# Two-layer retention and gated-MLP trunk over prompt and sample tokens

A Trainium2 kernel in Tile, and a series of changes to it. Each change is traced through the code, then its result is given.

The kernel streams weight matrices in pieces of four k-tiles: the sync queue loads a `raw` tile, ScalarE writes its rounded half `whi`, VectorE the remainder `wlo`, and TensorE forms three products per k-tile and 128-column half with `mm3`. A job is one 256-column output block made of `NPC` = 4 pieces. After the last piece of each job but the final one its evacuation generator is started, and one `tick()` per piece moves every active generator to its next yield, so yields fix where the code of retention, spatial gating and normalisation falls between the matmuls. Token-major copies go through DRAM tiles `zd`, written by `write_blocks` and read back by `read_blocks`. Tags with one to five slots hold the intermediates; waits for data and for slots are generated from the order in which the code touches each tile.

## The inputs

The reference program's inputs, by name, type and shape:

~~~text
x_prompt: float32 [1, 256, 2048]
x_sample: float32 [1, 32, 2048]
state_ret: float32 [2, 1, 8, 128, 256]
norm_g: float32 [2, 2048]
w_in: float32 [2, 2048, 16384]
ws: float32 [2, 8, 128, 128]
ws_b: float32 [2, 8, 128]
ln_g: float32 [2, 2048]
ln_b: float32 [2, 2048]
w_ret_out: float32 [2, 2048, 2048]
w_mlp_out: float32 [2, 2048, 2048]
w_o: float32 [2, 2048, 2048]
final_g: float32 [2048]
~~~

## The kernel

This version passes the check below.

~~~python
from contextlib import ExitStack
import numpy as np
import concourse.bass as bass
import concourse.tile as tile
from concourse import mybir
from concourse._compat import with_exitstack
F32 = mybir.dt.float32
F32R = mybir.dt.float32r
I32 = mybir.dt.int32
AF = mybir.ActivationFunctionType
ALU = mybir.AluOpType
P = 128
DM = 2048
DEPTH = 2
TP = 256
TS = 32
T = TP + TS
PAST = 128
NK = DM // P
NPR = DM // 256
H = 8
DK = 128
EPS = 1e-6
BLK = (0, 128, 160)
TOK = ((0, 128), (1, 128), (2, 32))
Q0, K0, V0, GR0, U0, VM0, GM0, AR0, AM0 = 0, 4, 8, 16, 24, 32, 40, 48, 56
W_RET, W_MLP, W_O = 64, 72, 80
NPAIRS = 88
KP = 4
NPC = NK // KP
LOOK = 3
WARM = 10
RAW = 4
@with_exitstack
def trunk(ctx: ExitStack, tc: tile.TileContext, a, o):
    nc = tc.nc
    V, S, PE = nc.vector, nc.scalar, nc.tensor
    sb = ctx.enter_context(tc.tile_pool(name="sb", bufs=1))
    psw = ctx.enter_context(tc.tile_pool(name="psw", bufs=2, space=bass.MemoryType.PSUM))
    psx = ctx.enter_context(tc.tile_pool(name="psx", bufs=4, space=bass.MemoryType.PSUM))
    dr = ctx.enter_context(tc.tile_pool(name="dr", bufs=1, space=bass.MemoryType.DRAM))
    ctx.enter_context(tc.manual_schedule())
    def st(shape, tag, dt=F32, bufs=1):
        return sb.tile(shape, dt, tag=tag, name=tag, bufs=bufs)
    def aux():
        return psx.tile([P, 512], F32, tag="aux", name="aux")
    xs = dr.tile([P, NK, T], F32, name="xs", tag="xs")
    ident = st([P, P], "ident")
    ones = st([P, 4], "ones")
    cos = st([P, T], "cos")
    sin = st([P, T], "sin")
    kdec = st([P, H, 3], "kdec")
    qdec = st([P, H, TS], "qdec")
    ng = st([P, DEPTH, NK], "ng")
    fg = st([P, NK], "fg")
    zero = st([P, P], "wsr", bufs=2)
    qdh = [st([P, P], f"qdh{i}", F32R) for i in range(2)]
    qdl = [st([P, P], f"qdl{i}", F32R) for i in range(2)]
    w2s = [st([P, P], f"w2s{i}", F32R) for i in range(2)]
    mvl = st([P, 3, 2], "mvl")
    rst = st([P, 3], "rstok")
    def load(dst, src):
        nc.sync.dma_start(out=dst, in_=src)
    def rsqrt(src, n, tag):
        v = st([P, n], tag + "v", bufs=2)
        V.tensor_scalar(out=v, in0=src, scalar1=EPS, scalar2=None, op0=ALU.add)
        return newton(v, n, tag)
    def newton(v, n, tag, wide=None):
        y = st([P, n], tag + "y", bufs=2)
        t = st([P, n], tag + "t", bufs=2)
        V.tensor_scalar(out=t.bitcast(I32), in0=v.bitcast(I32), scalar1=1, scalar2=None,
                        op0=ALU.logical_shift_right)
        V.tensor_scalar(out=y.bitcast(I32), in0=t.bitcast(I32), scalar1=-1, scalar2=0x5F3759DF,
                        op0=ALU.mult, op1=ALU.add)
        for i in range(3):
            V.scalar_tensor_tensor(out=t, in0=y, scalar=-0.5, in1=y, op0=ALU.mult, op1=ALU.mult)
            V.tensor_tensor(out=t, in0=t, in1=v, op=ALU.mult)
            if i == 2 and wide is not None:
                shape = [P, n, wide.shape[2]]
                V.scalar_tensor_tensor(out=wide, in0=t.unsqueeze(2).to_broadcast(shape), scalar=1.5,
                                       in1=y.unsqueeze(2).to_broadcast(shape), op0=ALU.add, op1=ALU.mult)
                return wide
            V.scalar_tensor_tensor(out=y, in0=t, scalar=1.5, in1=y, op0=ALU.add, op1=ALU.mult)
        return y
    def to_hi(src, hi):
        S.copy(out=hi, in_=src)
    def to_lo(src, hi, lo):
        V.tensor_tensor(out=lo, in0=src, in1=hi.bitcast(F32), op=ALU.subtract)
    def mm3(out, lh, ll, rh, rl, start=True, stop=True):
        PE.matmul(out, lh, rh, start=start, stop=False)
        PE.matmul(out, lh, rl, start=False, stop=False)
        PE.matmul(out, ll, rh, start=False, stop=stop)
    HALF = slice(64, 128)
    ODD = (slice(32, 64), slice(96, 128))
    def fourfold(x):
        z4 = st([P, 2, P], "z4")
        S.copy(out=z4.rearrange("p j (r t) -> p j r t", r=4),
               in_=x[:, :, TP:T].unsqueeze(2).to_broadcast([P, 2, 4, TS]))
        return z4
    class Set:
        def __init__(self, phys):
            self.phys = phys
            self.hi, self.lo = [None] * NPR, [None] * NPR
        def alloc(self, c):
            self.hi[c] = st([P, 2, T], f"{self.phys}h{c}", F32R)
            self.lo[c] = st([P, 2, T], f"{self.phys}l{c}", F32R)
            return self.hi[c], self.lo[c]
    state = {}
    def prep_hi(hs, c, x, g):
        hi, lo = hs.alloc(c)
        for jj in range(2):
            kt = 2 * c + jj
            S.activation(out=hi[:, jj], in_=x[:, jj], func=AF.Copy, scale=g[:, kt:kt + 1])
    def prep_lo(hs, c, x, g):
        hi, lo = hs.hi[c], hs.lo[c]
        for jj in range(2):
            kt = 2 * c + jj
            V.scalar_tensor_tensor(out=lo[:, jj], in0=x[:, jj], scalar=g[:, kt:kt + 1],
                                   in1=hi[:, jj].bitcast(F32), op0=ALU.mult, op1=ALU.subtract)
    def add_sq(c, x):
        if c == 0:
            state["acc2"] = st([P, 2, T], "acc2")
            S.activation(out=state["acc2"], in_=x, func=AF.Square)
            yield
        else:
            sq = st([P, 2, T], "z", bufs=3)
            S.activation(out=sq, in_=x, func=AF.Square)
            yield
            V.tensor_tensor(out=state["acc2"], in0=state["acc2"], in1=sq, op=ALU.add)
    def rs_gen(last=None):
        acc = state["acc2"][:, 0]
        parts = [acc]
        if last is None:
            V.tensor_tensor(out=acc, in0=acc, in1=state["acc2"][:, 1], op=ALU.add)
            x4 = st([P, P], "wsr", bufs=2)
            V.tensor_copy(out=x4.rearrange("p (r t) -> p r t", r=4),
                          in_=acc[:, TP:T].unsqueeze(1).to_broadcast([P, 4, TS]))
            yield
            yield
        else:
            parts.append(last)
        p = aux()
        PE.matmul(p[:, 0:3], ident, ones[:, 1:4], start=True, stop=False)
        for n, x in enumerate(parts):
            for b in range(3):
                t = x4 if b == 2 and last is None else x[:, BLK[b]:BLK[b] + P]
                PE.matmul(p[:, b:b + 1], t, ones[:, 0:1],
                          start=False, stop=(n == len(parts) - 1 and b == 2))
        v = st([P, 3], "rsv")
        V.tensor_scalar(out=v, in0=p[:, 0:3], scalar1=1.0 / DM, scalar2=EPS, op0=ALU.mult, op1=ALU.add)
        yb = newton(v, 3, "rs", st([P, 3, P], "z", bufs=3))
        yield
        yield
        p = aux()
        PE.matmul(p[:, 0:128], yb[:, 0], ident, start=True, stop=True)
        PE.matmul(p[:, 128:256], yb[:, 1], ident, start=True, stop=True)
        PE.matmul(p[:, 256:288], yb[:, 2], ident[:, 96:128], start=True, stop=True)
        if last is not None:
            state["rs"] = p[:, 0:T]
        else:
            rs = st([P, T], "rsb")
            S.copy(out=rs, in_=p[:, 0:T])
            S.copy(out=rst, in_=yb[:, :, 0])
            yield
            state["rs"] = rs
            cr, sr = st([P, T], "cosr"), st([P, T], "sinr")
            V.tensor_tensor(out=cr, in0=cos, in1=rs, op=ALU.mult)
            V.tensor_tensor(out=sr, in0=sin, in1=rs, op=ALU.mult)
            state["cr"], state["sr"] = cr, sr
    def bc2(x):
        return x.unsqueeze(1).to_broadcast([P, 2, T])
    def scaled(ps, tag="z", bufs=3):
        z = st([P, 2, T], tag, bufs=bufs)
        V.tensor_tensor(out=z, in0=ps[:, :, 0:T], in1=bc2(state["rs"]), op=ALU.mult)
        return z
    def put_tokens(zt, src):
        V.transpose(out=zt[:, :, 0:8], in_=src[:, :, 0:TP].rearrange("p j (b t) -> p j b t", t=TS))
        V.transpose(out=zt[:, :, 8:12], in_=src[:, :, TP:T].unsqueeze(2).to_broadcast([P, 2, 4, TS]))
    def write_blocks(zt):
        zd = dr.tile([24, 32, 4, 32], F32, name="zd", tag="zd", bufs=3)
        for q in range(4):
            load(zd[:, :, q].rearrange("x t c -> t x c"), zt[32 * q:32 * q + 32])
        return zd
    def read_blocks(zd, dst):
        load(dst, zd.rearrange("(y b) t a c -> (b t) y (a c)", b=4))
    def write_tokens(zt):
        return write_blocks(zt.rearrange("p j b c -> p (j b) c"))
    def read_tokens(zd, dst):
        read_blocks(zd, dst.rearrange("p j b c -> p (j b) c"))
    def halves2(p):
        return p.rearrange("p (j c) -> p j c", j=2)
    def evac_vm(l, c, ps):
        if state.get("vml") != l:
            state["vml"] = l
            state["bst"] = st([P, 3, NPR, 6], "bst")
        bst = state["bst"]
        zt = st([P, 2, 12, TS], "zt")
        put_tokens(zt, ps)
        zd = write_tokens(zt)
        yield
        yield
        if c == 0:
            state["vmt"] = st([P, NPR, 2, 3, P], "vmacc")
        vmt = state["vmt"]
        read_tokens(zd, vmt[:, c])
        yield
        yield
        yield
        while "rs" not in state:
            yield
        for b in range(3):
            S.activation(out=vmt[:, c, :, b], in_=vmt[:, c, :, b], func=AF.Gelu, scale=rst[:, b:b + 1])
        yield
        for b in range(3):
            V.bn_stats(out=bst[:, b, c], in_=vmt[:, c, :, b])
        if c == NPR - 1:
            for b in range(3):
                V.bn_aggr(out=mvl[:, b], in_=bst[:, b].rearrange("p a s -> p (a s)"))
            state["ln"] = rsqrt(mvl[:, :, 1], 3, "ln")
    def load_sgu(l, g):
        if g == NPR:
            return
        lg, lb = st([P, 416], "c0", bufs=2)[:, 0:256], st([P, 256], "c1", bufs=2)
        load(lg, a["ln_g"][l, g].partition_broadcast(P))
        load(lb, a["ln_b"][l, g].partition_broadcast(P))
        bs = st([P, 384], "wh", bufs=2)[:, 0:T]
        load(bs, a["ws_b"][l, g].partition_broadcast(P))
        wr = st([P, P], "wsr", bufs=2)
        load(wr, a["ws"][l, g])
        wq = st([P, TS], "wsq", bufs=2)
        load(wq, a["ws_s"][l, g])
        state["sgu", g] = (lg, lb, bs, wr, wq)
    def sgu_gen(l, g):
        if g == 0:
            load_sgu(l, 0)
        lg, lb, bs, wr, wq = state.pop(("sgu", g))
        while "ln" not in state:
            yield
        if g == 0:
            yield
        vmt, r = state["vmt"], state["ln"]
        if g == NPR - 1:
            state.pop("ln")
        V.memset(wr[64:128, 0:64], 0.0)
        w2 = st([P, 2, P], "wsp", F32R)
        to_hi(wr, w2[:, 0])
        wsk = st([P, TS], "wsk", F32R, bufs=2)
        to_hi(wq, wsk)
        for b in range(3):
            x = vmt[:, g, :, b]
            V.scalar_tensor_tensor(out=x, in0=x, scalar=mvl[:, b, 0:1], in1=halves2(lg),
                                   op0=ALU.subtract, op1=ALU.mult)
            V.scalar_tensor_tensor(out=x, in0=x, scalar=r[:, b:b + 1], in1=halves2(lb),
                                   op0=ALU.mult, op1=ALU.add)
            if b == 0:
                yield
                to_lo(wr, w2[:, 0], w2[:, 1])
                for q in ODD:
                    to_lo(wq[q], wsk[q], wsk[q])
        yield
        vh, vl = st([P, 2, 3, P], "vh", F32R, bufs=2), st([P, 2, 2, P], "vl", F32R, bufs=2)
        to_hi(vmt[:, g], vh)
        load(halves2(o["gv"][l, :, g * 256:g * 256 + 256]), vmt[0:TS, g, :, 2])
        load_sgu(l, g + 1)
        yield
        to_lo(vmt[:, g, :, 0:2], vh[:, :, 0:2], vl)
        to_lo(vmt[HALF, g, :, 2], vh[HALF, :, 2], vh[HALF, :, 2])
        yield
        while ("u", g) not in state:
            yield
        sg = st([P, 2, T], "rqh")
        ps_ = aux()
        for d in range(2):
            p = aux().rearrange("p (b h i) -> p b h i", b=2, h=2)
            for b in range(2):
                PE.matmul(p[:, b], vh[:, d, b], w2, start=True, stop=False)
                PE.matmul(p[:, b, 0], vl[:, d, b], w2[:, 0], start=False, stop=True)
            PE.matmul(ps_[:, d * TS:d * TS + TS], vh[:, d, 2], wsk, start=True, stop=True)
            x = sg[:, d, 0:TP].rearrange("p (b i) -> p b i", b=2)
            V.tensor_tensor(out=x, in0=p[:, :, 1], in1=bs[:, 0:TP].rearrange("p (b i) -> p b i", b=2), op=ALU.add)
            V.tensor_tensor(out=x, in0=p[:, :, 0], in1=x, op=ALU.add)
        V.tensor_tensor(out=sg[:, :, TP:T], in0=ps_[:, 0:2 * TS].rearrange("p (d i) -> p d i", d=2),
                        in1=bs[:, TP:T].unsqueeze(1).to_broadcast([P, 2, TS]), op=ALU.add)
        V.tensor_tensor(out=sg, in0=sg, in1=state.pop(("u", g)), op=ALU.mult)
        state["s", g] = sg
    def evac_u(l, g, ps):
        z = scaled(ps, "zu", 2)
        S.activation(out=z, in_=z, func=AF.Gelu)
        yield
        state["u", g] = z
    def evac_gm(l, g, ps):
        z = scaled(ps)
        S.activation(out=z, in_=z, func=AF.Silu)
        yield
        while ("s", g) not in state:
            yield
        V.tensor_tensor(out=z, in0=z, in1=state.pop(("s", g)), op=ALU.mult)
        hi, lo = state["mg"].alloc(g)
        to_hi(z, hi)
        yield
        to_lo(z, hi, lo)
    def evac_am(l, c, ps):
        z = scaled(ps)
        S.activation(out=z, in_=z, func=AF.Sigmoid)
        state["sig", c] = z
        return
        yield
    SIG = (("rqh", 1), ("rql", 1), ("rkh", 1), ("rkl", 1), ("zu", 2), ("zu", 2), ("z", 3), ("z", 3))
    def evac_ar(l, c, ps):
        z = scaled(ps, *SIG[c])
        S.activation(out=z, in_=z, func=AF.Sigmoid)
        state["sig", c] = z
        return
        yield
    def evac_mlp(l, c, ps):
        if c == 0:
            t = st([P, 8 * 768], "vmacc")
            n = NPR * 2 * T
            state["acc"] = t[:, 0:n].rearrange("p (c j t) -> p c j t", c=NPR, j=2)
            state["rows"] = t[:, n:n + 1536].rearrange("p (n j b c) -> p n j b c", n=2, j=2, b=3)
        V.tensor_tensor(out=state["acc"][:, c], in0=ps[:, :, 0:T], in1=state.pop(("sig", c)), op=ALU.mult)
        return
        yield
    def rotary(ps, tag, key):
        cr, sr = state["cr"], state["sr"]
        r = st([P, 2, T], "zu", bufs=2)
        t = st([P, 2, T], "z", bufs=3)
        V.tensor_tensor(out=r, in0=ps[:, :, 0:T], in1=bc2(cr), op=ALU.mult)
        bh = [64, 2, T]
        V.tensor_tensor(out=t[0:64], in0=ps[64:128, :, 0:T],
                        in1=sr[64:128].unsqueeze(1).to_broadcast(bh), op=ALU.mult)
        yield
        V.tensor_tensor(out=t[64:128], in0=ps[0:64, :, 0:T],
                        in1=sr[0:64].unsqueeze(1).to_broadcast(bh), op=ALU.mult)
        V.tensor_tensor(out=r, in0=r, in1=t, op=ALU.add)
        hi, lo = st([P, 2, T], tag + "h", F32R), st([P, 2, T], tag + "l", F32R)
        to_hi(r, hi)
        yield
        to_lo(r, hi, lo)
        state[key] = r, hi, lo
    def pre_q(l, hp):
        for h in (2 * hp, 2 * hp + 1):
            d = st([P, 416], "c0", bufs=2)
            load(d, a["dmask"][h])
            state["d", h] = d
    def evac_q(l, hp, ps):
        yield from rotary(ps, "rq", "q")
    def evac_k(l, hp, ps):
        yield from rotary(ps, "rk", "k")
        r, rh, rl = state["k"]
        q, qh, ql = state["q"]
        r4 = fourfold(r)
        zt = st([P, 2, 12, TS], "zt")
        put_tokens(zt, r)
        zd = write_tokens(zt)
        yield
        kf = state["rows"][:, 0]
        for jj in range(2):
            h = 2 * hp + jj
            p, p2 = aux(), aux()
            j0, j1 = slice(0, 128), slice(128, 256)
            mm3(p[:, 0:256], rh[:, jj, j0], rl[:, jj, j0], qh[:, jj, 0:256], ql[:, jj, 0:256])
            mm3(p[:, 256:384], rh[:, jj, j1], rl[:, jj, j1], qh[:, jj, j1], ql[:, jj, j1])
            PE.matmul(p2[:, 0:TS], r4[:, jj], q[:, jj, TP:T], start=True, stop=True)
            d = state.pop(("d", h))
            w = st([P, 2 * T], "z", bufs=3)
            V.tensor_tensor(out=w[:, 0:384], in0=p[:, 0:384], in1=d[:, 0:384], op=ALU.mult)
            V.tensor_tensor(out=w[:, 384:416], in0=p2[:, 0:TS], in1=d[:, 384:416], op=ALU.mult)
            V.tensor_tensor(out=w[:, 416:448], in0=q[:, jj, TP:T], in1=qdec[:, h], op=ALU.mult)
            wh, wl = st([P, 384], "wh", F32R, bufs=2), st([P, 384], "wl", F32R, bufs=2)
            w2 = w2s[jj][:, 0:TS]
            parts = ((w[:, 0:384], wh, wl), (w[:, 416:448], qdh[jj][:, 0:TS], qdl[jj][:, 0:TS]),
                     (w[HALF, 384:416], w2[HALF], w2[HALF]))
            for src, hi, lo in parts[:2]:
                to_hi(src, hi)
            to_hi(w[:, 384:416], w2)
            yield
            for src, hi, lo in parts:
                to_lo(src, hi, lo)
            state["w", h] = (wh, wl)
            if jj == 0:
                read_tokens(zd, kf)
        yield
        yield
        kh, kl = st([P, 2, 3, P], "kdh", F32R), st([P, 2, 2, P], "kdl", F32R)
        for jj in range(2):
            for b in range(3):
                dc = kdec[:, 2 * hp + jj, b:b + 1]
                S.activation(out=kh[:, jj, b], in_=kf[:, jj, b], func=AF.Copy, scale=dc)
        for jj in range(2):
            for b in range(3):
                q = HALF if b == 2 else slice(0, P)
                V.scalar_tensor_tensor(out=kl[:, jj, b] if b < 2 else kh[q, jj, b], in0=kf[q, jj, b],
                                       scalar=kdec[q, 2 * hp + jj, b:b + 1],
                                       in1=kh[q, jj, b].bitcast(F32), op0=ALU.mult, op1=ALU.subtract)
        state["kd"] = (kh, kl)
    def evac_v(l, h, ps):
        jj = h % 2
        zt = st([P, 2, 12, TS], "zt")
        put_tokens(zt, ps)
        zd = write_tokens(zt)
        yield
        yield
        s0 = st([P, 256], "c1", bufs=2)
        load(s0, a["s0"][l, h])
        vf = state["rows"][:, 1 - jj]
        read_tokens(zd, vf)
        yield
        yield
        yield
        s0h, s0l = st([P, 256], "s0h", F32R), st([P, 256], "s0l", F32R)
        vh, vl = st([P, 2, 3, P], "vh", F32R, bufs=2), st([P, 2, 2, P], "vl", F32R, bufs=2)
        for b in range(3):
            S.activation(out=vh[:, :, b], in_=vf[:, :, b], func=AF.Copy, scale=rst[:, b:b + 1])
        to_hi(s0, s0h)
        yield
        to_lo(s0, s0h, s0l)
        for b in range(2):
            V.scalar_tensor_tensor(out=vl[:, :, b], in0=vf[:, :, b], scalar=rst[:, b:b + 1],
                                   in1=vh[:, :, b].bitcast(F32), op0=ALU.mult, op1=ALU.subtract)
        for q in ODD:
            V.scalar_tensor_tensor(out=vh[q, :, 2], in0=vf[q, :, 2], scalar=rst[q, 2:3],
                                   in1=vh[q, :, 2].bitcast(F32), op0=ALU.mult, op1=ALU.subtract)
        yield
        while ("w", h) not in state or "kd" not in state:
            yield
        wh, wl = state.pop(("w", h))
        kh, kl = state["kd"]
        if jj:
            state.pop("kd")
        po, pq = aux(), aux()
        v0, v1, u0, u1 = vh[:, :, 0], vh[:, :, 1], vl[:, :, 0], vl[:, :, 1]
        pa, pb, pc = halves2(po[:, 0:256]), halves2(po[:, 256:512]), pq[:, 0:256]
        mm3(pa, wh[:, 0:128], wl[:, 0:128], v0, u0)
        mm3(pb, wh[:, 128:256], wl[:, 128:256], v0, u0, stop=False)
        mm3(pb, wh[:, 256:384], wl[:, 256:384], v1, u1, start=False)
        PE.matmul(halves2(pc), w2s[jj], vh[:, :, 2], start=True, stop=False)
        mm3(pc, qdh[jj], qdl[jj], s0h, s0l, start=False)
        bst = st([P, 3, 6], "gst", bufs=2)
        mv = st([P, 3, 2], "mvg", bufs=2)
        src = (po[:, 0:256], po[:, 256:512], pq[:, 0:256])
        for b in range(3):
            V.bn_stats(out=bst[:, b], in_=src[b])
        for b in range(3):
            V.bn_aggr(out=mv[:, b], in_=bst[:, b])
        y = rsqrt(mv[:, :, 1], 3, "gn")
        nb = st([P, 3], "gnb", bufs=2)
        V.scalar_tensor_tensor(out=nb, in0=mv[:, :, 0], scalar=-1.0, in1=y, op0=ALU.mult, op1=ALU.mult)
        yield
        on = st([P, 3, 256], "on")
        for b in range(3):
            S.activation(out=on[:, b], in_=src[b], func=AF.Identity, bias=nb[:, b:b + 1], scale=y[:, b:b + 1])
        p = aux()
        mm3(halves2(p[:, 0:256]), kh[:, jj, 0], kl[:, jj, 0], v0, u0, stop=False)
        mm3(halves2(p[:, 0:256]), kh[:, jj, 1], kl[:, jj, 1], v1, u1, start=False)
        PE.matmul(halves2(p[:, 256:512]), kh[:, jj, 2], vh[:, :, 2], start=True, stop=True)
        so = st([P, 2, 256], "so")
        S.copy(out=so[:, 0], in_=p[:, 0:256])
        V.scalar_tensor_tensor(out=so[:, 1], in0=s0, scalar=float(GAMMA[h] ** TS), in1=p[:, 256:512],
                               op0=ALU.mult, op1=ALU.add)
        yield
        load(o["sp"][l, h], so[:, 0])
        load(o["ss"][l, h], so[:, 1])
        zt = st([P, 24, TS], "zt")
        V.transpose(out=zt, in_=on.rearrange("p b (f t) -> p (b f) t", t=TS))
        zd = write_blocks(zt)
        yield
        yield
        zr = state["rows"][:, 1 - jj].rearrange("p j b c -> p (j b) c")
        read_blocks(zd, zr)
        yield
        yield
        yield
        state["on", h] = zr.rearrange("p (b j) t -> p j b t", b=3)
    def evac_gr(l, h, ps):
        z = scaled(ps)
        S.activation(out=z, in_=z, func=AF.Silu)
        yield
        while ("on", h) not in state:
            yield
        on = state.pop(("on", h))
        x = z[:, :, 0:TP].rearrange("p j (b t) -> p j b t", b=2)
        V.tensor_tensor(out=x, in0=x, in1=on[:, :, 0:2], op=ALU.mult)
        V.tensor_tensor(out=z[:, :, TP:T], in0=z[:, :, TP:T], in1=on[:, :, 2, 0:TS], op=ALU.mult)
        hi, lo = state["rg"].alloc(h)
        to_hi(z, hi)
        yield
        to_lo(z, hi, lo)
    def evac_ret(l, c, ps):
        z = state.pop(("sig", c))
        V.tensor_tensor(out=z, in0=ps[:, :, 0:T], in1=z, op=ALU.mult)
        V.tensor_tensor(out=z, in0=z, in1=state["acc"][:, c], op=ALU.add)
        hi, lo = state["mr"].alloc(c)
        to_hi(z, hi)
        yield
        to_lo(z, hi, lo)
    def load_x(l, c):
        if c < NPR:
            x = st([P, 2, T], "zu", bufs=2)
            load(x, (a["x"] if l == 0 else xs)[:, 2 * c:2 * c + 2])
            state["x", c] = x
    def pre_o(l, c):
        if c == 0:
            load_x(l, 0)
            load_x(l, 1)
    def evac_o(l, c, ps):
        x = state.pop(("x", c))
        V.tensor_tensor(out=x, in0=ps[:, :, 0:T], in1=x, op=ALU.add)
        if l + 1 < DEPTH:
            hs = state["h"]
            prep_hi(hs, c, x, ng[:, l + 1])
            sq = add_sq(c, x)
            next(sq)
            yield
            prep_lo(hs, c, x, ng[:, l + 1])
            run(sq)
            load(xs[:, 2 * c:2 * c + 2], x)
            if c == NPR - 1:
                state.pop("rs")
                start(rs_gen())
        else:
            if c == 0:
                state["yg"] = st([P, NPR, 2, T], "vmacc")
            scale_out(c, x, 0)
            scale_out(c, x, 1)
            sq = add_sq(c, x)
            next(sq)
            yield
            run(sq)
        load_x(l, c + 2)
    def run(gen):
        for _ in gen:
            pass
    def scale_out(c, x, jj):
        kt = 2 * c + jj
        S.activation(out=state["yg"][:, c, jj], in_=x[:, jj], func=AF.Copy, scale=fg[:, kt:kt + 1])
    def evac_last(jj, c, p):
        x, acc2 = state["x", c], state["acc2"]
        V.tensor_tensor(out=x[:, jj], in0=p, in1=x[:, jj], op=ALU.add)
        sq = st([P, 2, T], "z", bufs=3)[:, 0]
        V.tensor_tensor(out=sq, in0=x[:, jj], in1=x[:, jj], op=ALU.mult)
        if jj == 0:
            V.tensor_tensor(out=acc2[:, 0], in0=acc2[:, 0], in1=acc2[:, 1], op=ALU.add)
            V.tensor_tensor(out=acc2[:, 0], in0=acc2[:, 0], in1=sq, op=ALU.add)
        scale_out(c, x, jj)
        return sq
    jobs = []
    sets = {}
    for l in range(DEPTH):
        A, B = ("A", "B") if l % 2 == 0 else ("B", "A")
        hs, mg, rg, mr = Set(A), Set(B), Set(B), Set(A)
        sets[l] = (hs, mg, rg, mr)
        def job(pair, ops, fn, c, pre=None, l=l):
            jobs.append((l, pair, ops, fn, c, pre))
        for c in range(NPR):
            job(VM0 + c, hs, evac_vm, c)
        for g in range(NPR):
            job(U0 + g, hs, evac_u, g, lambda l, g: start(sgu_gen(l, g)))
            job(GM0 + g, hs, evac_gm, g)
        job(AM0, hs, evac_am, 0)
        for c in range(NPR):
            if c + 1 < NPR:
                job(AM0 + c + 1, hs, evac_am, c + 1)
            job(W_MLP + c, mg, evac_mlp, c)
        for hp in range(H // 2):
            job(Q0 + hp, hs, evac_q, hp, pre_q)
            job(K0 + hp, hs, evac_k, hp)
            for jj in range(2):
                job(V0 + 2 * hp + jj, hs, evac_v, 2 * hp + jj)
            for jj in range(2):
                job(GR0 + 2 * hp + jj, hs, evac_gr, 2 * hp + jj)
        for c in range(NPR):
            job(AR0 + c, hs, evac_ar, c)
        for c in range(NPR):
            job(W_RET + c, rg, evac_ret, c)
        for c in range(NPR):
            job(W_O + c, mr, evac_o, c, pre_o)
    pieces = [(j, i) for j in range(2, len(jobs)) for i in range(NPC)]
    pieces = [(0, 0), (1, 0), (0, 1), (0, 2), (1, 1), (0, 3), (1, 2), (1, 3)] + pieces
    raws, halves = {}, {}
    def emit_raw(s):
        if s >= len(pieces):
            return
        j, i = pieces[s]
        l, pair = jobs[j][0], jobs[j][1]
        r = st([P, KP, 256], "raw", bufs=RAW)
        n = KP if s else KP // 2
        for k in range(0, KP, n):
            yield
            load(r[:, k:k + n], wsrc(l, pair)[:, i * KP + k:i * KP + k + n])
        raws[s] = r
    def wsrc(l, pair):
        if pair < 64:
            return a["w_in"][l, pair]
        return a[("w_ret", "w_mlp", "w_o")[(pair - 64) // 8]][l, (pair - 64) % 8]
    def emit_hi(s):
        if s >= len(pieces):
            return
        h = st([P, KP, 256], "whi", F32R, bufs=LOOK + 2)
        to_hi(raws[s], h)
        halves[s] = (h, None)
    def emit_lo(s):
        if s >= len(pieces):
            return
        r, h = raws.pop(s), halves[s][0]
        lo = st([P, KP, 256], "wlo", F32R, bufs=LOOK + 1)
        to_lo(r, h, lo)
        halves[s] = (h, lo)
    active = []
    def start(gen):
        active.append(gen)
    def tick():
        for g in list(active):
            try:
                next(g)
            except StopIteration:
                active.remove(g)
    x0 = st([P, NPR, 2, T], "vmacc")
    hs0 = sets[0][0]
    def load0(c):
        load(x0[:, c], a["x"][:, 2 * c:2 * c + 2])
    def prep0(c):
        prep_hi(hs0, c, x0[:, c], ng[:, 0])
        prep_lo(hs0, c, x0[:, c], ng[:, 0])
    V.memset(zero, 0.0)
    V.memset(ones, 0.0)
    V.memset(ones[:, 0:1], 1.0)
    V.memset(mvl, 1.0)
    S.copy(out=fg[:, 0:1], in_=ones[:, 0:1])
    warm = aux()
    for _ in range(WARM):
        PE.matmul(warm[:, 0:P], zero, zero, start=True, stop=True)
    load(ng, a["norm_g"])
    load0(0)
    first = emit_raw(0)
    next(first)
    next(first)
    load0(1)
    run(first)
    run(emit_raw(1))
    load0(2)
    load0(3)
    run(emit_raw(2))
    load0(4)
    load0(5)
    run(emit_raw(3))
    for q in qdh + qdl:
        S.copy(out=q, in_=zero)
    for q in w2s:
        S.copy(out=q, in_=zero)
    prep0(0)
    h0 = st([P, KP, 256], "whi", F32R, bufs=LOOK + 2)
    l0 = st([P, KP, 256], "wlo", F32R, bufs=LOOK + 1)
    r0 = raws.pop(0)
    for k in range(0, KP, KP // 2):
        ks = slice(k, k + KP // 2)
        if k:
            prep0(1)
        to_hi(r0[:, ks], h0[:, ks])
        to_lo(r0[:, ks], h0[:, ks], l0[:, ks])
    halves[0] = h0, l0
    emit_hi(1)
    emit_lo(1)
    prep0(2)
    prep0(3)
    emit_hi(2)
    emit_lo(2)
    prep0(4)
    prep0(5)
    run(emit_raw(4))
    load0(6)
    load0(7)
    run(emit_raw(5))
    for n, t in (("ident", ident), ("cos", cos), ("sin", sin), ("kdec", kdec), ("qdec", qdec),
                 ("final_g", fg)):
        load(t, a[n])
    emit_hi(3)
    run(emit_raw(6))
    tiles = {}
    last = len(jobs) - 1
    for s, (j, i) in enumerate(pieces):
        l, pair, ops, fn, c, pre = jobs[j]
        emit_hi(s + LOOK + 1)
        emit_lo(s + LOOK)
        run(emit_raw(s + LOOK + RAW))
        if s == 1:
            prep0(6)
            prep0(7)
        if i == 0:
            if j == last:
                tiles[j] = [aux(), aux()]
            else:
                ps = psw.tile([P, 2, 512], F32, tag="ps", name="ps")
                tiles[j] = [ps[:, 0], ps[:, 1], ps]
            hs, mg, rg, mr = sets[l]
            state["mg"], state["rg"], state["mr"] = mg, rg, mr
            if l + 1 < DEPTH:
                state["h"] = sets[l + 1][0]
            if pre is not None:
                pre(l, c)
        po = tiles[j]
        h, lo = halves.pop(s)
        def mm(k, jj):
            kt = i * KP + k
            xh, xl = ops.hi[kt // 2][:, kt % 2], ops.lo[kt // 2][:, kt % 2]
            cs = slice(jj * 128, jj * 128 + 128)
            mm3(po[jj][:, 0:T], h[:, k, cs], lo[:, k, cs], xh, xl,
                start=(kt == 0), stop=(kt == NK - 1))
        if j == last and i == NPC - 1:
            for jj in range(2):
                for k in range(KP):
                    mm(k, jj)
                last_sq = evac_last(jj, c, po[jj][:, 0:T])
        else:
            for k in range(KP):
                for jj in range(2):
                    mm(k, jj)
            if i == NPC - 1:
                start(fn(l, c, po[2]))
        tick()
        if 1 <= s < 5:
            for cc in (2 * s - 2, 2 * s - 1):
                start(add_sq(cc, x0[:, cc]))
        if s == 5:
            start(rs_gen())
    while active:
        tick()
    run(rs_gen(last_sq))
    yg, rs = state["yg"], state["rs"]
    for jj in range(2):
        V.tensor_tensor(out=yg[:, 0, jj], in0=rs, in1=yg[:, 0, jj], op=ALU.mult)
        load(o["y"][:, jj], yg[:, 0, jj])
    for c in range(1, NPR):
        V.tensor_tensor(out=yg[:, c], in0=bc2(rs), in1=yg[:, c], op=ALU.mult)
        load(o["y"][:, 2 * c:2 * c + 2], yg[:, c])
GAMMA = [1.0 - 2.0 ** (-5.0 - h) for h in range(H)]
def _consts():
    f = np.float32
    half = DK // 2
    inv = f(1) / np.power(f(10000), np.arange(half, dtype=f) / f(half))
    pos = np.concatenate([np.arange(TP), PAST + np.arange(TS)]).astype(f)
    ang = (inv[:, None] * pos[None, :]).astype(np.float64)
    c, s = np.cos(ang).astype(f), np.sin(ang).astype(f)
    g = np.array(GAMMA, dtype=np.float64)
    i = np.arange(TP)
    sc = DK ** -0.5
    jb, ib = np.arange(P)[:, None], i[None, :]
    causal = (ib // 64) >= (jb // 64)
    d = np.where(causal[None], g[:, None, None] ** np.abs(ib - jb)[None], 0.0) * sc
    kd = np.zeros((P, H, 3))
    p = np.arange(P)[:, None]
    for b in range(2):
        kd[:, :, b] = g[None, :] ** (TP - 1 - (p + b * P)) * sc
    kd[:, :, 2] = g[None, :] ** (TS - 1 - p % TS) * sc
    d = np.concatenate([d, d[:, :, :P], np.tile(d[:, :TS, :TS], (1, P // TS, 1))], -1)
    qd = g[None, :, None] ** (np.arange(TS)[None, None, :] + 1.0)
    return {
        "cos": np.concatenate([c, c], 0),
        "sin": np.concatenate([s, -s], 0),
        "dmask": d.astype(f),
        "kdec": kd.astype(f),
        "qdec": np.ascontiguousarray(np.broadcast_to(qd, (P, H, TS))).astype(f),
        "ident": np.eye(P, dtype=f),
    }
def kernel(**inputs):
    import concourse.bacc as _bacc
    from concourse.bass_utils import run_bass_kernel_spmd as _run
    x = {k: np.asarray(v) for k, v in inputs.items()}
    cc = np.ascontiguousarray
    def pmajor(v):
        return cc(np.moveaxis(v.reshape(v.shape[:-1] + (NK, P)), -1, 0))
    def wlay(w):
        n = w.shape[-1] // 256
        return cc(w.reshape(DEPTH, NK, P, n, 256).transpose(0, 3, 2, 1, 4))
    xt = np.concatenate([x["x_prompt"][0], x["x_sample"][0]], 0).T.reshape(NK, P, T)
    wsb = x["ws_b"]
    arrays = {
        "x": cc(xt.transpose(1, 0, 2)),
        "w_in": wlay(x["w_in"]),
        "w_ret": wlay(x["w_ret_out"]),
        "w_mlp": wlay(x["w_mlp_out"]),
        "w_o": wlay(x["w_o"]),
        "norm_g": pmajor(x["norm_g"]),
        "final_g": pmajor(x["final_g"]),
        "ws": cc(x["ws"].transpose(0, 1, 3, 2)),
        "ws_s": cc(np.tile(x["ws"].transpose(0, 1, 3, 2)[:, :, :TS, :TS], (1, 1, P // TS, 1))),
        "ws_b": cc(np.concatenate([wsb, wsb, wsb[:, :, :TS]], -1)),
        "ln_g": cc(x["ln_g"].reshape(DEPTH, NPR, 256)),
        "ln_b": cc(x["ln_b"].reshape(DEPTH, NPR, 256)),
        "s0": cc(x["state_ret"][:, 0]),
    }
    arrays.update(_consts())
    outs = {
        "y": (P, NK, T),
        "sp": (DEPTH, H, DK, 256),
        "ss": (DEPTH, H, DK, 256),
        "gv": (DEPTH, TS, DM),
    }
    nc = _bacc.Bacc("TRN2", target_bir_lowering=False, num_devices=1, dynamic_dma_scratch_size=1024)
    a, o = {}, {}
    for n, v in arrays.items():
        a[n] = nc.dram_tensor(f"in_{n}", v.shape, mybir.dt.from_np(v.dtype), kind="ExternalInput").ap()
    for n, shape in outs.items():
        o[n] = nc.dram_tensor(f"out_{n}", shape, F32, kind="ExternalOutput").ap()
    with tile.TileContext(nc) as tc:
        trunk(tc, a, o)
    r = _run(nc, [{f"in_{n}": v for n, v in arrays.items()}], core_ids=[0]).results[0]
    y = r["out_y"].transpose(2, 1, 0).reshape(T, DM)
    return (
        cc(y[None, :TP]),
        cc(y[None, TP:]),
        r["out_sp"][:, None],
        r["out_ss"][:, None],
        r["out_gv"][:, None],
    )
~~~

## The check

Each version is built for the chip and then run in the instruction-level simulator with its race detector on. The run must end, and the outputs must be finite and agree with the reference within bounds. A version can fail by a data race (a PSUM bank conflict among them), a semaphore race, a deadlock, NaN or inf, wrong values, a read of memory that it has not written, or a refusal by the build. The simulator fills memory that was never written with NaN and refuses most reads of bytes that still belong to an earlier tile. Tile gives a tile its slot at its first write; tiles of one tag take their slots in the order in which the code first writes them, while other ready work may be reordered; a deadlock over slots is found when the kernel is built.

## Change 1, to the kernel above

~~~diff
--- before.py
+++ after.py
@@ -57,6 +57,7 @@
     qdh = [st([P, P], f"qdh{i}", F32R) for i in range(2)]
     qdl = [st([P, P], f"qdl{i}", F32R) for i in range(2)]
     w2s = [st([P, P], f"w2s{i}", F32R) for i in range(2)]
+    ons = st([P, P], "ons")
     mvl = st([P, 3, 2], "mvl")
     rst = st([P, 3], "rstok")
     def load(dst, src):
@@ -205,7 +206,6 @@
         read_tokens(zd, vmt[:, c])
         yield
         yield
-        yield
         while "rs" not in state:
             yield
         for b in range(3):
@@ -236,8 +236,6 @@
         lg, lb, bs, wr, wq = state.pop(("sgu", g))
         while "ln" not in state:
             yield
-        if g == 0:
-            yield
         vmt, r = state["vmt"], state["ln"]
         if g == NPR - 1:
             state.pop("ln")
@@ -343,6 +341,9 @@
             d = st([P, 416], "c0", bufs=2)
             load(d, a["dmask"][h])
             state["d", h] = d
+            s0 = st([P, 256], "c1", bufs=2)
+            load(s0, a["s0"][l, h])
+            state["s0", h] = s0
     def evac_q(l, hp, ps):
         yield from rotary(ps, "rq", "q")
     def evac_k(l, hp, ps):
@@ -352,8 +353,8 @@
         r4 = fourfold(r)
         zt = st([P, 2, 12, TS], "zt")
         put_tokens(zt, r)
+        yield
         zd = write_tokens(zt)
-        yield
         kf = state["rows"][:, 0]
         for jj in range(2):
             h = 2 * hp + jj
@@ -381,7 +382,6 @@
             if jj == 0:
                 read_tokens(zd, kf)
         yield
-        yield
         kh, kl = st([P, 2, 3, P], "kdh", F32R), st([P, 2, 2, P], "kdl", F32R)
         for jj in range(2):
             for b in range(3):
@@ -398,23 +398,20 @@
         jj = h % 2
         zt = st([P, 2, 12, TS], "zt")
         put_tokens(zt, ps)
+        s0 = state.pop(("s0", h))
+        s0h, s0l = st([P, 256], "s0h", F32R), st([P, 256], "s0l", F32R)
+        to_hi(s0, s0h)
+        yield
+        to_lo(s0, s0h, s0l)
         zd = write_tokens(zt)
         yield
-        yield
-        s0 = st([P, 256], "c1", bufs=2)
-        load(s0, a["s0"][l, h])
         vf = state["rows"][:, 1 - jj]
         read_tokens(zd, vf)
         yield
         yield
-        yield
-        s0h, s0l = st([P, 256], "s0h", F32R), st([P, 256], "s0l", F32R)
         vh, vl = st([P, 2, 3, P], "vh", F32R, bufs=2), st([P, 2, 2, P], "vl", F32R, bufs=2)
         for b in range(3):
             S.activation(out=vh[:, :, b], in_=vf[:, :, b], func=AF.Copy, scale=rst[:, b:b + 1])
-        to_hi(s0, s0h)
-        yield
-        to_lo(s0, s0h, s0l)
         for b in range(2):
             V.scalar_tensor_tensor(out=vl[:, :, b], in0=vf[:, :, b], scalar=rst[:, b:b + 1],
                                    in1=vh[:, :, b].bitcast(F32), op0=ALU.mult, op1=ALU.subtract)
@@ -447,9 +444,12 @@
         nb = st([P, 3], "gnb", bufs=2)
         V.scalar_tensor_tensor(out=nb, in0=mv[:, :, 0], scalar=-1.0, in1=y, op0=ALU.mult, op1=ALU.mult)
         yield
-        on = st([P, 3, 256], "on")
-        for b in range(3):
+        on = st([P, 2, 256], "on")
+        for b in range(2):
             S.activation(out=on[:, b], in_=src[b], func=AF.Identity, bias=nb[:, b:b + 1], scale=y[:, b:b + 1])
+        for e in range(2):
+            S.activation(out=ons[e * TS:e * TS + TS], in_=pq[0:TS, e * 128:e * 128 + 128], func=AF.Identity,
+                         bias=nb[0:TS, 2:3], scale=y[0:TS, 2:3])
         p = aux()
         mm3(halves2(p[:, 0:256]), kh[:, jj, 0], kl[:, jj, 0], v0, u0, stop=False)
         mm3(halves2(p[:, 0:256]), kh[:, jj, 1], kl[:, jj, 1], v1, u1, start=False)
@@ -459,19 +459,9 @@
         V.scalar_tensor_tensor(out=so[:, 1], in0=s0, scalar=float(GAMMA[h] ** TS), in1=p[:, 256:512],
                                op0=ALU.mult, op1=ALU.add)
         yield
+        state["on", h] = on
         load(o["sp"][l, h], so[:, 0])
         load(o["ss"][l, h], so[:, 1])
-        zt = st([P, 24, TS], "zt")
-        V.transpose(out=zt, in_=on.rearrange("p b (f t) -> p (b f) t", t=TS))
-        zd = write_blocks(zt)
-        yield
-        yield
-        zr = state["rows"][:, 1 - jj].rearrange("p j b c -> p (j b) c")
-        read_blocks(zd, zr)
-        yield
-        yield
-        yield
-        state["on", h] = zr.rearrange("p (b j) t -> p j b t", b=3)
     def evac_gr(l, h, ps):
         z = scaled(ps)
         S.activation(out=z, in_=z, func=AF.Silu)
@@ -479,9 +469,15 @@
         while ("on", h) not in state:
             yield
         on = state.pop(("on", h))
-        x = z[:, :, 0:TP].rearrange("p j (b t) -> p j b t", b=2)
-        V.tensor_tensor(out=x, in0=x, in1=on[:, :, 0:2], op=ALU.mult)
-        V.tensor_tensor(out=z[:, :, TP:T], in0=z[:, :, TP:T], in1=on[:, :, 2, 0:TS], op=ALU.mult)
+        p = [aux(), aux()]
+        for e in range(2):
+            for b in range(2):
+                PE.transpose(p[e][:, b * P:b * P + P], on[:, b, e * 128:e * 128 + 128], ident)
+            if e == 0:
+                PE.transpose(p[0][:, TP:TP + P], ons, ident)
+        V.tensor_tensor(out=z[:, 0], in0=z[:, 0], in1=p[0][:, 0:T], op=ALU.mult)
+        V.tensor_tensor(out=z[:, 1, 0:TP], in0=z[:, 1, 0:TP], in1=p[1][:, 0:TP], op=ALU.mult)
+        V.tensor_tensor(out=z[:, 1, TP:T], in0=z[:, 1, TP:T], in1=p[0][:, T:T + TS], op=ALU.mult)
         hi, lo = state["rg"].alloc(h)
         to_hi(z, hi)
         yield
@@ -567,7 +563,6 @@
             job(K0 + hp, hs, evac_k, hp)
             for jj in range(2):
                 job(V0 + 2 * hp + jj, hs, evac_v, 2 * hp + jj)
-            for jj in range(2):
                 job(GR0 + 2 * hp + jj, hs, evac_gr, 2 * hp + jj)
         for c in range(NPR):
             job(AR0 + c, hs, evac_ar, c)
@@ -648,6 +643,7 @@
         S.copy(out=q, in_=zero)
     for q in w2s:
         S.copy(out=q, in_=zero)
+    S.copy(out=ons, in_=zero)
     prep0(0)
     h0 = st([P, KP, 256], "whi", F32R, bufs=LOOK + 2)
     l0 = st([P, KP, 256], "wlo", F32R, bufs=LOOK + 1)
~~~

It preloads `s0` in `pre_q`, replaces the DRAM round trip of `on` with PE transposes of `on` and `ons` in `evac_gr`, alternates the V and GR jobs, and moves or drops several yields. Two things are to be checked: whether each `c1` slot can be released for the next pair's `s0`, and whether `ons` keeps one head's sample rows until that head's `evac_gr` has transposed them.

Count pieces from a pair's Q job, one `tick()` per piece: Q 0–3, K 4–7, V 8–11, GR 12–15, the second V 16–19, its GR 20–23. An evacuation's first part runs at its job's last piece. `kd` is set at 13, so `so[:, 1]`, the last read of `s0`, is six yields into `evac_v`: piece 17, and piece 25 for the second head. The next `pre_q` is at piece 24. Its first `c1` load finds a free slot. Its second waits on the sync queue for piece 25, whose work needs `vf`, loaded at 21, and raws up to 29, loaded at 22. All of these are ahead of the waiting load, so no circle forms.

ScalarE writes rows 0–63 of `ons` at piece 17. `state["on", h]` is set at 18, and the GR generator, later in `active`, issues its transposes of `ons` in that same tick. The next write is at 25 and waits for those transposes; it is transposed at 26, and the following write is at 41. Rows 64–127 keep the zeros of `S.copy(out=ons, in_=zero)`.

Verdict: it passes the check.

Result: the version passed the check.

## Change 2, to the kernel above

~~~diff
--- before.py
+++ after.py
@@ -343,6 +343,9 @@
             d = st([P, 416], "c0", bufs=2)
             load(d, a["dmask"][h])
             state["d", h] = d
+            s0 = st([P, 256], "c1", bufs=2)
+            load(s0, a["s0"][l, h])
+            state["s0", h] = s0
     def evac_q(l, hp, ps):
         yield from rotary(ps, "rq", "q")
     def evac_k(l, hp, ps):
@@ -408,6 +411,7 @@
         yield
         yield
         yield
+        s0 = state.pop(("s0", h))
         s0h, s0l = st([P, 256], "s0h", F32R), st([P, 256], "s0l", F32R)
         vh, vl = st([P, 2, 3, P], "vh", F32R, bufs=2), st([P, 2, 2, P], "vl", F32R, bufs=2)
         for b in range(3):
~~~

It has `pre_q` load `s0` for both heads of a pair into `c1` tiles, and has `evac_v` take that tile after its own `s0` allocation and load, which stay. Two things are to be checked: whether the `c1` load kept in `evac_v` can get one of the two slots without waiting on work behind it, and whether the popped `s0` still holds head `h` at its last read.

`pre_q` writes two `c1` tiles at the first piece of a pair, one per head, and `c1` has `bufs=2`. The popped tile of a head is read by `to_hi(s0, s0h)`, by `to_lo(s0, s0h, s0l)` and last by `so[:, 1]`, so both slots stay held until those lines of the two `evac_v` generators. Two yields into the first of them, `s0 = st([P, 256], "c1", bufs=2)` and its load ask for a third slot.

The Trainium skill, page "DMA: Bandwidth & Descriptors", places a DMA's wait on the issuing sequencer before dispatch, so the sync queue stops at this load. Next on that queue is `read_tokens(zd, vf)`. Without `vf` there is no `vh`, without `vh` no product `p[:, 256:512]`, and without it `so[:, 1]` never reads the first preloaded tile. That slot is never freed. The other belongs to the second head, whose `vf` is read on the same queue, further back. The circle is closed: three tiles, two slots.

The popped `s0` itself stays intact, since it keeps its slot; the wait alone decides.

Verdict: it deadlocks.

Result: the version deadlocked.

~~~text
DeadlockException: Deadlock detected!
Tile c1_6275 (needed by I-6276, InstDMACopy from kernel.py::63) is waiting for a slot of tag 'c1' (without tag= or offset=, a tile's tag is its name) of pool 'sb' (bufs=2); all of that tag's slots are held by c1_5771, c1_5775.
If the tiles on a line above must be live at the same time, raise bufs= for their tag or give some of them another tag.
  line 809, in kernel: with tile.TileContext(nc) as tc:
~~~

## Change 3, on top of change 1

~~~diff
--- before.py
+++ after.py
@@ -177,17 +177,14 @@
     def put_tokens(zt, src):
         V.transpose(out=zt[:, :, 0:8], in_=src[:, :, 0:TP].rearrange("p j (b t) -> p j b t", t=TS))
         V.transpose(out=zt[:, :, 8:12], in_=src[:, :, TP:T].unsqueeze(2).to_broadcast([P, 2, 4, TS]))
-    def write_blocks(zt):
+    def write_tokens(zt):
         zd = dr.tile([24, 32, 4, 32], F32, name="zd", tag="zd", bufs=3)
         for q in range(4):
-            load(zd[:, :, q].rearrange("x t c -> t x c"), zt[32 * q:32 * q + 32])
+            S.dma_start(out=zd[:, :, q].rearrange("x t c -> t x c"),
+                        in_=zt[32 * q:32 * q + 32].rearrange("p j b c -> p (j b) c"))
         return zd
-    def read_blocks(zd, dst):
-        load(dst, zd.rearrange("(y b) t a c -> (b t) y (a c)", b=4))
-    def write_tokens(zt):
-        return write_blocks(zt.rearrange("p j b c -> p (j b) c"))
     def read_tokens(zd, dst):
-        read_blocks(zd, dst.rearrange("p j b c -> p (j b) c"))
+        load(dst.rearrange("p j b c -> p (j b) c"), zd.rearrange("(y b) t a c -> (b t) y (a c)", b=4))
     def halves2(p):
         return p.rearrange("p (j c) -> p j c", j=2)
     def evac_vm(l, c, ps):
@@ -197,8 +194,8 @@
         bst = state["bst"]
         zt = st([P, 2, 12, TS], "zt")
         put_tokens(zt, ps)
+        yield
         zd = write_tokens(zt)
-        yield
         yield
         if c == 0:
             state["vmt"] = st([P, NPR, 2, 3, P], "vmacc")
~~~

It issues the `zd` writes from the ScalarE DMA queue, folds `write_blocks` and `read_blocks` into `write_tokens` and `read_tokens`, and puts a yield before the write in `evac_vm`. Two things are to be checked: whether each `read_tokens` on the sync queue waits for all four ScalarE writes of its `zd`, and whether the single `zt` slot is refilled only after those writes have read it.

Each `write_tokens` issues four `S.dma_start` calls, one per `q`, which together fill `zd`; `read_tokens` reads all of `zd` on the sync queue. In every generator the write comes at least one yield before the read: pieces 10 and 11 of a pair for K, 12 and 13 for the first V, 20 and 21 for the second. The read touches the bytes of all four writes, so it waits for four completions. The Trainium skill, page "DMA: Bandwidth & Descriptors", names the full completion semaphore as the ordering between two such DMAs, whichever queues issue them. With `bufs=3` for `zd`, each tile is read back before the next is written.

`zt` has one slot, released after all its accessors, which include the four ScalarE DMAs. K fills it at 9 and writes it out at 10, V at 11 and 12, the second V at 19 and 20. In `evac_vm` the write is one piece after `put_tokens`, and fills are at least two pieces apart. Each refill by `V.transpose` therefore follows the four reads in code and waits for them, and those reads wait on earlier transposes and earlier work on the ScalarE queue.

Verdict: it passes the check.

Result: the version passed the check.

## Change 4, to the kernel above

~~~diff
--- before.py
+++ after.py
@@ -343,6 +343,9 @@
             d = st([P, 416], "c0", bufs=2)
             load(d, a["dmask"][h])
             state["d", h] = d
+            s0 = st([P, 256], "c1", bufs=2)
+            load(s0, a["s0"][l, h])
+            state["s0", h] = s0
     def evac_q(l, hp, ps):
         yield from rotary(ps, "rq", "q")
     def evac_k(l, hp, ps):
@@ -398,23 +401,22 @@
         jj = h % 2
         zt = st([P, 2, 12, TS], "zt")
         put_tokens(zt, ps)
+        s0 = state.pop(("s0", h))
+        s0h, s0l = st([P, 256], "s0h", F32R), st([P, 256], "s0l", F32R)
+        to_hi(s0, s0h)
         zd = write_tokens(zt)
         yield
-        yield
-        s0 = st([P, 256], "c1", bufs=2)
-        load(s0, a["s0"][l, h])
+        to_lo(s0, s0h, s0l)
+        yield
         vf = state["rows"][:, 1 - jj]
         read_tokens(zd, vf)
         yield
         yield
         yield
-        s0h, s0l = st([P, 256], "s0h", F32R), st([P, 256], "s0l", F32R)
         vh, vl = st([P, 2, 3, P], "vh", F32R, bufs=2), st([P, 2, 2, P], "vl", F32R, bufs=2)
         for b in range(3):
             S.activation(out=vh[:, :, b], in_=vf[:, :, b], func=AF.Copy, scale=rst[:, b:b + 1])
-        to_hi(s0, s0h)
-        yield
-        to_lo(s0, s0h, s0l)
+        yield
         for b in range(2):
             V.scalar_tensor_tensor(out=vl[:, :, b], in0=vf[:, :, b], scalar=rst[:, b:b + 1],
                                    in1=vh[:, :, b].bitcast(F32), op0=ALU.mult, op1=ALU.subtract)
~~~

It loads `s0` in `pre_q` and moves its split into `s0h` and `s0l` to the start of `evac_v`, dropping the later split. Two things are to be checked: whether the single `s0h` and `s0l` slots can pass to the next head without blocking work the previous head's `mm3` needs, and whether both `c1` tiles stay valid until `so` reads `s0`.

Count pieces from a pair's Q job: Q 0–3, K 4–7, V 8–11, the second V 12–15. The first head's `evac_v` now runs `to_hi` at piece 11, `to_lo` at 12, `read_tokens` at 13, the `vh` activations at 16, the `vl` work at 17 and the `mm3` into `pc` at 18. The second head's `to_hi(s0, s0h)` comes at 15. `s0h` has one slot, held by the first head until the `mm3` of 18.

That `to_hi` is a ScalarE copy, and the Trainium skill, page "PSUM — Partial Sum Buffer", calls the ScalarE queue strict FIFO. Behind it stand the first head's `vh` activations of piece 16. The copy waits for `mm3`, `mm3` waits for `vh`, and `vh` waits behind the copy. `emit_hi(20)` of piece 16 is stuck on the same queue, so `raw` 20 keeps its slot, and `raw` 24 finds all four taken.

The `c1` tiles are sound: `so` would read them at 19 and 23, before the next `pre_q` at 24. The circle over `s0h` decides.

Verdict: it deadlocks.

Result: the version deadlocked.

~~~text
DeadlockException: Deadlock detected!
Tile s0h_6357 (needed by I-6359, InstTensorCopy from kernel.py::86) is waiting for a slot of tag 's0h' (without tag= or offset=, a tile's tag is its name) of pool 'sb' (bufs=1); all of that tag's slots are held by s0h_6206.
Tile raw_6406 (needed by I-6407, InstDMACopy from kernel.py::63) is waiting for a slot of tag 'raw' (without tag= or offset=, a tile's tag is its name) of pool 'sb' (bufs=4); all of that tag's slots are held by raw_6253, raw_6284, raw_6328, raw_6369.
If the tiles on a line above must be live at the same time, raise bufs= for their tag or give some of them another tag.
  line 807, in kernel: with tile.TileContext(nc) as tc:
~~~

## Change 5, to the kernel above

~~~diff
--- before.py
+++ after.py
@@ -343,6 +343,9 @@
             d = st([P, 416], "c0", bufs=2)
             load(d, a["dmask"][h])
             state["d", h] = d
+            s0 = st([P, 256], "c1", bufs=2)
+            load(s0, a["s0"][l, h])
+            state["s0", h] = s0
     def evac_q(l, hp, ps):
         yield from rotary(ps, "rq", "q")
     def evac_k(l, hp, ps):
@@ -398,17 +401,18 @@
         jj = h % 2
         zt = st([P, 2, 12, TS], "zt")
         put_tokens(zt, ps)
+        s0 = state.pop(("s0", h))
+        s0h, s0l = st([P, 256], "s0h", F32R), st([P, 256], "s0l", F32R)
+        to_hi(s0, s0h)
         zd = write_tokens(zt)
         yield
-        yield
-        s0 = st([P, 256], "c1", bufs=2)
-        load(s0, a["s0"][l, h])
+        to_lo(s0, s0h, s0l)
+        yield
         vf = state["rows"][:, 1 - jj]
         read_tokens(zd, vf)
         yield
         yield
         yield
-        s0h, s0l = st([P, 256], "s0h", F32R), st([P, 256], "s0l", F32R)
         vh, vl = st([P, 2, 3, P], "vh", F32R, bufs=2), st([P, 2, 2, P], "vl", F32R, bufs=2)
         for b in range(3):
             S.activation(out=vh[:, :, b], in_=vf[:, :, b], func=AF.Copy, scale=rst[:, b:b + 1])
~~~

It loads `s0` in `pre_q` and splits it into `s0h` and `s0l` at the start of `evac_v`, while the later split of the same tiles stays. Two things are to be checked: whether the next head's early `to_hi` can wait for the single `s0h` slot without holding up the previous head, and whether `s0` is still intact in its `c1` slot at the second split.

Count pieces from a pair's Q job: K 4–7, V 8–11, the second V 12–15, one `tick()` each. For the first head `evac_v` splits `s0` at pieces 11 and 12, issues `read_tokens` at 13, runs the `vh` activations and the second `to_hi` at 16, the second `to_lo` and the `vl` work at 17, and the `mm3` into `pc` at 18. The second head's early `to_hi` comes at 15. `s0h` has one slot, and the first head keeps it through its second split until the `mm3` of 18.

ScalarE's queue is strict FIFO. The copy of piece 15 waits for that slot; behind it stand the first head's `vh` activations and second `to_hi`. `mm3` needs `vh`, so the slot's release waits on work queued behind the copy that waits for the slot. `emit_hi(20)` of piece 16 is held there too, so `raw` 20 is not released, and `raw` 24 at piece 17 finds all four slots in use.

`s0` is intact for the second split: its `c1` tile is held until `so` reads it, and no other line writes it. The single `s0h` slot decides.

Verdict: it deadlocks.

Result: the version deadlocked.

~~~text
DeadlockException: Deadlock detected!
Tile s0h_6357 (needed by I-6359, InstTensorCopy from kernel.py::86) is waiting for a slot of tag 's0h' (without tag= or offset=, a tile's tag is its name) of pool 'sb' (bufs=1); all of that tag's slots are held by s0h_6206.
Tile raw_6407 (needed by I-6408, InstDMACopy from kernel.py::63) is waiting for a slot of tag 'raw' (without tag= or offset=, a tile's tag is its name) of pool 'sb' (bufs=4); all of that tag's slots are held by raw_6253, raw_6284, raw_6328, raw_6369.
If the tiles on a line above must be live at the same time, raise bufs= for their tag or give some of them another tag.
  line 809, in kernel: with tile.TileContext(nc) as tc:
~~~

## Change 6, to the kernel above

~~~diff
--- before.py
+++ after.py
@@ -205,7 +205,6 @@
         read_tokens(zd, vmt[:, c])
         yield
         yield
-        yield
         while "rs" not in state:
             yield
         for b in range(3):
@@ -343,6 +342,9 @@
             d = st([P, 416], "c0", bufs=2)
             load(d, a["dmask"][h])
             state["d", h] = d
+            s0 = st([P, 256], "c1", bufs=2)
+            load(s0, a["s0"][l, h])
+            state["s0", h] = s0
     def evac_q(l, hp, ps):
         yield from rotary(ps, "rq", "q")
     def evac_k(l, hp, ps):
@@ -381,7 +383,6 @@
             if jj == 0:
                 read_tokens(zd, kf)
         yield
-        yield
         kh, kl = st([P, 2, 3, P], "kdh", F32R), st([P, 2, 2, P], "kdl", F32R)
         for jj in range(2):
             for b in range(3):
@@ -398,17 +399,17 @@
         jj = h % 2
         zt = st([P, 2, 12, TS], "zt")
         put_tokens(zt, ps)
+        s0 = state.pop(("s0", h))
+        s0h, s0l = st([P, 256], "s0h", F32R), st([P, 256], "s0l", F32R)
+        to_hi(s0, s0h)
         zd = write_tokens(zt)
         yield
-        yield
-        s0 = st([P, 256], "c1", bufs=2)
-        load(s0, a["s0"][l, h])
+        to_lo(s0, s0h, s0l)
+        yield
         vf = state["rows"][:, 1 - jj]
         read_tokens(zd, vf)
         yield
         yield
-        yield
-        s0h, s0l = st([P, 256], "s0h", F32R), st([P, 256], "s0l", F32R)
         vh, vl = st([P, 2, 3, P], "vh", F32R, bufs=2), st([P, 2, 2, P], "vl", F32R, bufs=2)
         for b in range(3):
             S.activation(out=vh[:, :, b], in_=vf[:, :, b], func=AF.Copy, scale=rst[:, b:b + 1])
@@ -468,7 +469,6 @@
         yield
         zr = state["rows"][:, 1 - jj].rearrange("p j b c -> p (j b) c")
         read_blocks(zd, zr)
-        yield
         yield
         yield
         state["on", h] = zr.rearrange("p (b j) t -> p j b t", b=3)
~~~

It preloads `s0` in `pre_q`, adds an early split into `s0h` and `s0l` in `evac_v` beside the later one, and drops a yield in four places. Two things are to be checked: whether the single `s0h` and `s0l` slots can pass between consecutive heads without a cycle of waits, and whether reads of `vmt`, `kf`, `vf` and `zr` still wait for their DMAs.

Count pieces from a pair's Q job: K 4–7, V 8–11, the second V 12–15. The first head's `evac_v` splits `s0` at 11 and 12, reads `vf` in at 13, runs the `vh` activations and second `to_hi` at 15, the second `to_lo` and `vl` work at 16, and `mm3` into `pc` at 17. The second head's early `to_hi` is also at 15, but the first head stands earlier in `active`, so its ScalarE work is ahead in the FIFO. At 16 its VectorE work likewise precedes the second head's `to_lo`. Weights for pieces 16 and 17 were split by 14, and `kd` is set at 13. Nothing `mm3` needs lies behind the waiting copy, so 17 runs and frees both slots.

The dropped yields move readers, not their order. `kf` is loaded at 11 and read at 13, `vf` at 13 and 15, `zr` at 21 and 23; `vmt[:, c]` is loaded at least two yields before its Gelu. Each DMA precedes its reader in code and writes the bytes that reader takes, so the reader waits for its completion.

Verdict: it passes the check.

Result: the version passed the check.

## Change 7, on top of change 6

~~~diff
--- before.py
+++ after.py
@@ -413,9 +413,7 @@
         vh, vl = st([P, 2, 3, P], "vh", F32R, bufs=2), st([P, 2, 2, P], "vl", F32R, bufs=2)
         for b in range(3):
             S.activation(out=vh[:, :, b], in_=vf[:, :, b], func=AF.Copy, scale=rst[:, b:b + 1])
-        to_hi(s0, s0h)
-        yield
-        to_lo(s0, s0h, s0l)
+        yield
         for b in range(2):
             V.scalar_tensor_tensor(out=vl[:, :, b], in0=vf[:, :, b], scalar=rst[:, b:b + 1],
                                    in1=vh[:, :, b].bitcast(F32), op0=ALU.mult, op1=ALU.subtract)
~~~

It removes the second `to_hi` and `to_lo` of `s0` in `evac_v`, leaving the split at the start of the function and one yield in place. Two things are to be checked: whether the early split writes all of `s0h` and `s0l` that `mm3` into `pc` reads, and whether those single-slot tiles stay with one head until that `mm3` has read them.

`to_hi(s0, s0h)` copies the whole `[P, 256]` tile on ScalarE, and one yield later `to_lo(s0, s0h, s0l)` writes all 256 columns of `s0l` on VectorE. `mm3(pc, qdh[jj], qdl[jj], s0h, s0l, start=False)` reads exactly those columns, at piece 17 of the pair for the first head, against writes at 11 and 12. The removed calls wrote the same values a second time. So every operand is written, and the matmuls wait for both writers.

Each tag has one slot. The second head's `to_hi` comes at piece 15 and its `to_lo` at 16, before the first head's `mm3` at 17, so both wait. At 15 the first head, earlier in `active`, has already queued its `vh` activations on ScalarE, ahead of that copy. At 16 its `vl` work and the `ODD` subtractions are queued on VectorE ahead of that `to_lo`. Both queues are strict FIFO. `kd` is set at 13 and the weights of pieces 16 and 17 were split by 14, so `mm3` waits on nothing behind the stalled copy. It reads the first head's tiles, and only then do the slots pass on.

Verdict: it passes the check.

Result: the version passed the check.

## Change 8, on top of change 3

~~~diff
--- before.py
+++ after.py
@@ -409,6 +409,9 @@
         vh, vl = st([P, 2, 3, P], "vh", F32R, bufs=2), st([P, 2, 2, P], "vl", F32R, bufs=2)
         for b in range(3):
             S.activation(out=vh[:, :, b], in_=vf[:, :, b], func=AF.Copy, scale=rst[:, b:b + 1])
+        to_hi(s0, s0h)
+        yield
+        to_lo(s0, s0h, s0l)
         for b in range(2):
             V.scalar_tensor_tensor(out=vl[:, :, b], in0=vf[:, :, b], scalar=rst[:, b:b + 1],
                                    in1=vh[:, :, b].bitcast(F32), op0=ALU.mult, op1=ALU.subtract)
@@ -441,12 +444,9 @@
         nb = st([P, 3], "gnb", bufs=2)
         V.scalar_tensor_tensor(out=nb, in0=mv[:, :, 0], scalar=-1.0, in1=y, op0=ALU.mult, op1=ALU.mult)
         yield
-        on = st([P, 2, 256], "on")
-        for b in range(2):
+        on = st([P, 3, 256], "on")
+        for b in range(3):
             S.activation(out=on[:, b], in_=src[b], func=AF.Identity, bias=nb[:, b:b + 1], scale=y[:, b:b + 1])
-        for e in range(2):
-            S.activation(out=ons[e * TS:e * TS + TS], in_=pq[0:TS, e * 128:e * 128 + 128], func=AF.Identity,
-                         bias=nb[0:TS, 2:3], scale=y[0:TS, 2:3])
         p = aux()
         mm3(halves2(p[:, 0:256]), kh[:, jj, 0], kl[:, jj, 0], v0, u0, stop=False)
         mm3(halves2(p[:, 0:256]), kh[:, jj, 1], kl[:, jj, 1], v1, u1, start=False)
~~~

It adds a second split of `s0` into `s0h` and `s0l` in `evac_v`, widens `on` to three blocks, and removes the activations that write `ons`. Two things are to be checked: whether the second split completes before `mm3` into `pc` reads the tiles, and whether `ons` holds the head's normalized sample rows when `evac_gr` transposes it.

In `evac_v` the second `to_hi(s0, s0h)` follows the `vh` activations, and `to_lo(s0, s0h, s0l)` comes one yield later. The `mm3` into `pc` is another yield on, so it follows both rewrites in code and waits for them; they store the same split again. Counted from the pair's Q job, that `mm3` is at piece 17 and the next head's first `to_hi` at 19, so the single slots pass on cleanly. The first place holds.

`ons` is now written by one line, `S.copy(out=ons, in_=zero)`, before the loop. The normalised sample rows go to `on[:, 2]`, but `evac_gr` transposes `on[:, b, ...]` only for `b` in 0 and 1, and takes the samples from `PE.transpose(p[0][:, TP:TP + P], ons, ident)`. That transpose yields zeros in every head.

Columns `TP:T` of `z[:, 0]` are multiplied by `p[0][:, TP:T]` and those of `z[:, 1]` by `p[0][:, T:T + TS]`, all zero. The retention branch vanishes for the 32 sample tokens. Sample rows of `y` are wrong, as are `ss` and `gv` of the second layer; prompt columns use blocks 0 and 1 and stay right.

Verdict: it gives wrong values.

Result: the version gave wrong values.

~~~text
output 0 (1, 256, 2048): relative error 2.791e-06 (under 2e-2 is asked for); farthest at (0, 229, 110): 6.103918552398682 for 6.104056358337402
output 1 (1, 32, 2048): relative error 3.764e-01 (under 2e-2 is asked for); farthest at (0, 17, 1157): 0.17205315828323364 for -15.803170204162598
output 2 (2, 1, 8, 128, 256): relative error 2.028e-06 (under 2e-2 is asked for); farthest at (1, 0, 6, 80, 220): 3.5757222175598145 for 3.575737714767456
output 3 (2, 1, 8, 128, 256): relative error 1.781e-01 (under 2e-2 is asked for); farthest at (1, 0, 4, 53, 8): 0.5001828074455261 for -0.27717870473861694
output 4 (2, 1, 32, 2048): relative error 1.973e-01 (under 2e-2 is asked for); farthest at (1, 0, 9, 395): 26.011241912841797 for 12.237493515014648
~~~
